# A change to a kernel

A Trainium2 kernel in raw Bass. Each change is traced through the code before it is run; then its result is given, and at the end why.

## The inputs

From the reference program:

~~~python
D_MODEL = 1024
BATCH = 1
SEQ = 256
DEPTH = 1
MIX_WIDTH = D_MODEL
FNET_WIDTH = MIX_WIDTH // 2
FNET_GROUPS = 4
FNET_GROUP_DIM = FNET_WIDTH // FNET_GROUPS
HEAD_DIM = 64
N_Q_HEADS = (MIX_WIDTH - FNET_WIDTH) // HEAD_DIM
N_KV_HEADS = 2
GQA_GROUP = N_Q_HEADS // N_KV_HEADS
ATTN_WIDTH = N_Q_HEADS * HEAD_DIM
KV_WIDTH = N_KV_HEADS * HEAD_DIM
IN_WIDTH = FNET_WIDTH + ATTN_WIDTH + 2 * KV_WIDTH
D_FF = 2752
GRID_W = 64
AXIS_DIM = HEAD_DIM // 2
ROPE_THETA = 10000.0
Q_BLOCK = 128
EPS = 1e-6
DEPTH_2 = 2
N_A = DEPTH_2 // 2
N_B = DEPTH_2 - N_A
CONV_W = 3
N_HEADS = 8
HEAD_DIM_2 = D_MODEL // N_HEADS
BLOCK = 256
TOPK = 3
Q_CHUNK = 32
ROT_DIM = HEAD_DIM_2 // 4
ROPE_THETA_2 = 500000.0
MEM_LEN = 256
MEM_HEADS = 4
MEM_HEAD_DIM = D_MODEL // MEM_HEADS
D_FF_2 = ((8 * D_MODEL + 3 * 256 - 1) // (3 * 256)) * 256
_drawn_inputs = setup_inputs
def setup_inputs(seed=0):
    out = dict(first_inputs(seed))
    for name, value in second_inputs(seed + 1).items():
        if name != "x":
            out[name + "_2"] = value
    return out
def setup_inputs(seed=0):
    import zlib
    import numpy as np
    out = dict(_drawn_inputs(seed))
    spreads = {}
    factors = {'fnet_b': 2.73,
     'q_norm': 8.0,
     'k_norm': 8.0,
     'norm_mem_2': 8.0,
     'norm_memkv_2': 8.0,
     'norm_ffn_2': 3.566,
     'norm_final_2': 2.799,
     'kv_norm_2': 8.0}
    for name, (base, spread) in spreads.items():
        noise = np.random.default_rng([zlib.crc32(name.encode()), seed]).standard_normal(out[name].shape)
        drawn = base * np.exp(spread * noise) if base else spread * noise
        out[name] = __import__('jax').numpy.asarray(drawn.astype(out[name].dtype))
    for name, factor in factors.items():
        out[name] = (out[name] * factor).astype(out[name].dtype)
    return out
~~~

## The kernel

This version passes the check below. Parts that the changes do not touch are left out, as marked.

~~~python
from contextlib import ExitStack
import numpy as np
import concourse.bass as bass
from concourse import mybir
F32 = mybir.dt.float32
F32R = mybir.dt.float32r
I32 = mybir.dt.int32
ALU = mybir.AluOpType
ACT = mybir.ActivationFunctionType
AX = mybir.AxisListType
P = 128
S = 256
D = 1024
KB = D // P
KP = KB // 2
NT = S // P
TILE = 16
RING = 3
FF = 22
WARM = 12
LAST = 2752 % P
EPS = 1e-6
GQ_DIM, MEM_DIM, MOBA_DIM = 64, 256, 128
GQ_HEADS = 10
# ... lines 25 to 39 left out
FIRST, COUNT = {}, {}
_t = 0
for _name, _n in STREAM:
    FIRST[_name], COUNT[_name] = _t, _n
# ... lines 44 to 59 left out
PAIR, OUT, EMPTIED, REST, RESTS, TAKEN = {}, {}, {}, {}, [], {}
# ... lines 61 to 64 left out
        PAIR[_name, _j] = _p
# ... lines 66 to 102 left out
def columns(table):
    at, out = 0, {}
# ... lines 105 to 111 left out
SUMS = ["x0", "mem", "mix", "ffn2", "mix0", "mem0", "ffn0", "mix1", "mem1", "ffn1", "final"]
SUM = {n: i for i, n in enumerate(SUMS)}
FOLDED = [n for n in SUMS if n not in ("mix0", "final")]
FOLD = {n: i for i, n in enumerate(FOLDED)}
# ... lines 116 to 133 left out
def program(nc, weights, x_t, mem_t, vectors, consts, fourier, fnet_w, positions, out_t):
    ctx = ExitStack()
    with ctx:
        def sb(name, shape, dt=F32):
            return ctx.enter_context(nc.sbuf_tensor(name, shape, dt))
        def sem(name):
            return ctx.enter_context(nc.semaphore(name))
        raw = [sb(f"raw{i}", [P, TILE, P]) for i in range(RING)]
        wt = [sb(f"wt{i}", [P, 2, TILE, P], F32R) for i in range(RING)]
        x = sb("x", [P, KB, S])
        work = sb("work", [P, KB, S])
# ... lines 145 to 147 left out
        q_t = sb("q_t", [P, KB, S])
# ... lines 149 to 152 left out
        ones = sb("ones", [P, P])
# ... lines 154 to 166 left out
        root = sb("root", [P, 3, 2 * GQ_HEADS])
        table_s = sb("table_s", [P, NT])
        col_x = sb("col_x", [P, NT])
# ... lines 170 to 183 left out
        bank = ctx.enter_context(nc.psum_tensor("bank", [P, 8, 2 * S], F32))
        acc = [bank[:, 4 + i, :].rearrange("p (a s) -> p a s", a=2) for i in range(4)]
        stat = acc[3]
        feat, seq = (bank[:, 2 * B + i, :].rearrange("p (a s) -> p a s", a=2) for i in range(2))
        def pair_banks(name, j):
            return bank[:, 2 * PAIR[name, j]:2 * PAIR[name, j] + 2, :]
        def v(name, i=0):
            if name == "gain2":
                return gain2[:, i:i + 1]
            a = VCOL[name][0] + i
            return vec[:, a:a + 1]
# ... lines 195 to 197 left out
        def both(t, n=2, rows=P):
# ... lines 199 to 202 left out
            return slice(2 * b, 2 * b + 2)
        landed = [sem(f"weights_landed{i}") for i in range(RING)]
        start_landed = [sem(f"start_landed{i}") for i in range(KP + 2 * (RING - 1))]
        start_hi, start_lo = sem("start_hi"), sem("start_lo")
        x_landed = [sem(f"x_landed{b}") for b in range(KP)]
        vec_landed, mem_landed, const_landed = sem("vec_landed"), sem("mem_landed"), sem("const_landed")
        fourier_landed = sem("fourier_landed")
        ones_set, pads_set = sem("ones_set"), sem("pads_set")
        weight_hi, weight_lo = sem("weight_hi"), sem("weight_lo")
        tile_done = sem("tile_done")
        taken, rest_copied, drained, copied_out = sem("taken"), sem("rest_copied"), sem("drained"), sem("copied_out")
# ... lines 214 to 219 stand in the diff
        linked = sem("linked")
        trig_ready, trig_done = sem("trig_ready"), sem("trig_done")
        qk_squared, qk_sum, qk_root, qk_spread, qk_normed, qk_done = (
            sem(n) for n in ("qk_squared", "qk_sum", "qk_root", "qk_spread", "qk_normed", "qk_done"))
        v_turned, v_copied = sem("v_turned"), sem("v_copied")
        f_feat, f_feat_copied, f_seq, f_seq_copied, f_out, f_rounded, f_split = (
            sem(n) for n in ("f_feat", "f_feat_copied", "f_seq", "f_seq_copied", "f_out", "f_rounded", "f_split"))
        a_scores, a_max, a_exp, a_probs, a_turned, a_turned_copied, a_out, a_rounded, a_split = (
            sem(n) for n in ("a_scores", "a_max", "a_exp", "a_probs", "a_turned", "a_turned_copied", "a_out",
                             "a_rounded", "a_split"))
        z_whole, tap_begun, tap_whole, tap_scaled = (sem(n) for n in ("z_whole", "tap_begun", "tap_whole", "tap_scaled"))
        y_whole, y_rounded, y_split = sem("y_whole"), sem("y_rounded"), sem("y_split")
        x_scaled = sem("x_scaled")
        head_turned = sem("head_turned")
        out_gained, out_ready, stored = sem("out_gained"), sem("out_ready"), sem("stored")
        EMPTIES = {"added": added, "drained": drained, "copied_out": copied_out, "taken": taken}
# ... lines 236 to 240 left out
        def landings(t):
            n = 0
            for u in range(t % RING, t + 1, RING):
# ... lines 244 to 265 left out
        def _(sp):
# ... lines 267 to 274 left out
            def tiles(t0, t1):
                for t in range(t0, t1):
                    sp.wait_ge(weight_lo, t - RING + 1)
                    sp.dma_start(raw[t % RING][:], weights[t]).then_inc(landed[t % RING], 16)
            def down_tiles(n):
                t0 = FIRST[f"down{n}"]
                for i in range(FF // 2):
                    slot = (t0 + i) % RING
                    sp.wait_ge(weight_lo, t0 + i - RING + 1)
# ... lines 284 to 306 left out
            for b in range(KP):
                sp.wait_ge(out_ready, b + 1)
                sp.dma_start(out_t[:, pair(b), :], work[:, pair(b), :]).then_inc(stored, 16)
            sp.wait_ge(stored, 16 * KP)
        @block.gpsimd
        def _(pool):
            pool.memset(ones[:], 1.0).then_inc(ones_set, 1)
            pool.memset(weigh[:, :, 0:1], 1.0).then_inc(ones_set, 1)
            pool.memset(z_s[:, :, 0:2], 0.0).then_inc(pads_set, 1)
            def conv():
                pool.wait_ge(spread_taken, SUM["mix0"] + 1)
# ... lines 318 to 324 left out
            for i, name in enumerate(FOLDED):
                for b in range(1, KP):
                    pool.wait_ge(squared, KP * SUM[name] + b + 1)
                    if b > 1:
                        pool.wait_ge(folded, KP * i + b - 1)
                    pool.tensor_tensor(work[:, 0:2, :], work[:, 0:2, :], work[:, pair(b), :], ALU.add).then_inc(folded, 1)
                pool.wait_ge(folded, KP * i + KP - 1)
                pool.tensor_tensor(work[:, 0, :], work[:, 0, :], work[:, 1, :], ALU.add).then_inc(folded, 1)
# ... lines 333 to 335 left out
        def _(pe):
            def with_hi(out, hi, a, first):
                return pe.matmul(out, hi, a.rearrange("p a s -> p (a s)"), start=first, stop=False, skip_group_check=True)
            def with_rest(out, lo, a, last):
                return pe.matmul(out[:, S:2 * S], lo, a[:, 0, :], start=False, stop=last, skip_group_check=True)
            def square_tile(t, out, a, ready=None, beside={}, in_parts=False, ks=(0, KB), ms=2, cuts=(), narrow=False):
                w = wt[t % RING]
                for k0, k1 in zip((ks[0], *cuts), (*cuts, ks[1])):
                    if k0 == 0 and not in_parts:
                        pe.wait_ge(weight_hi, t + 1)
                    for k in range(k0, k1):
# ... lines 347 to 351 left out
                        for m in range(ms):
                            if narrow:
                                for i in range(2):
                                    pe.matmul(out[:, m, 0:S], w[:, 0, m * KB + k, :], a[:, k, i, :], start=k == i == 0, stop=False,
                                              skip_group_check=True)
# ... lines 357 to 360 left out
                    for k in range(k0, k1):
                        for m in range(ms):
                            home = out[:, m, 0:S] if narrow else out[:, m, S:2 * S]
                            mm = pe.matmul(home, w[:, 1, m * KB + k, :], a[:, k, 0, :], start=False, stop=k == KB - 1,
                                           skip_group_check=True)
                if ks[1] == KB:
                    mm.then_inc(tile_done, 1)
            def narrow_values(t, out, a, w, beside, ks):
# ... lines 369 to 380 left out
                for k in range(*ks):
                    for n in range(NT):
                        mm = pe.matmul(o[n], a[:, k, 0, tok[n]], w[:, 1, :, k, :], start=False, stop=k == KB - 1, skip_group_check=True)
                if ks[1] == KB:
                    mm.then_inc(tile_done, 1)
            def value_tile(t, out, a, beside={}, ks=(0, KB), narrow=False):
# ... lines 387 to 394 left out
                for k in range(*ks):
                    if k in beside:
                        beside[k]()
                    for n in range(NT):
                        pe.matmul(o[n], a[:, k, 0, tok[n]], w[:, :, :, k, :], start=k == 0, stop=False, skip_group_check=True)
                for k in range(*ks):
                    for n in range(NT):
                        mm = pe.matmul(o[n][:, 1], a[:, k, 1, tok[n]], w[:, 0, :, k, :], start=False, stop=k == KB - 1,
                                       skip_group_check=True)
                if ks[1] == KB:
                    mm.then_inc(tile_done, 1)
            def operand(name):
                return lambda k: [(split_done, KP * OPERAND[name] + k // 2 + 1)] if k % 2 == 0 else []
            def emptied(name, j):
                if EMPTIED[name, j]:
                    by, count = EMPTIED[name, j]
                    pe.wait_ge(EMPTIES[by], count)
            def banks_for(name, j, fresh=True):
                if fresh:
                    emptied(name, j)
                return pair_banks(name, j)
            def sums(name, ks=None):
                pe.wait_ge(ones_set, 2)
                if SUM[name]:
# ... lines 419 to 429 stand in the diff
                    for n in range(NT):
                        mm = pe.matmul(at[:, 0, cols * n:cols * (n + 1)], work[:, k, n * P:(n + 1) * P],
                                       weigh[:, k, 0:cols], start=k == 0 and n == 0, stop=k == blocks[-1], skip_group_check=True)
                if not ks or ks[1] == len(blocks):
                    mm.then_inc(summed, 1)
            def spread_diagonal(count, half, at=stat):
                pe.wait_ge(factor, count)
                for t in range(NT):
                    mm = pe.matmul(at[:, half, t * P:(t + 1) * P], ones[:], diag[:, t, :], start=True, stop=True)
                mm.then_inc(spread, 1)
            def spread_factor(name):
                spread_diagonal(DIAG[name], 1, acc[0] if name == "final" else stat)
            def norm(name, start=False):
                if start:
                    return {1: {7: lambda: sums(name)}, 2: {5: lambda: spread_factor(name)}}
                if name not in DIAG:
                    return {1: {5: lambda: sums(name)}}
                return {1: {5: lambda: sums(name)}, 2: {1: lambda: spread_factor(name)}}
            def gate_up(n, name):
                phase = f"gu{n}"
                t0 = FIRST[phase]
                for j in range(FF):
                    ready = operand(name) if j == 0 else None
                    in_parts = n == 0 and j < RING
# ... lines 454 to 458 left out
                    square_tile(t0 + j, banks_for(phase, j), xn, ready=ready, in_parts=in_parts,
                                beside=norm(name, n == 0).get(j, {}), ms=1 if j == FF - 1 and n < 2 else 2,
                                cuts=((2, 4, 6) if j == 0 else (4,)) if in_parts else (6,) if j == 0 else ())
            def down(n_ffn, norm_name, beside={}):
                name = f"down{n_ffn}"
                t0 = FIRST[name]
                def run(i, half0, d, ks, ms):
                    w = wt[(t0 + i) % RING]
                    blocks = [(8 * half0 + 4 * n + m, k, m, bank[:, 2 * PAIR[name, 2 * d + m // 2] + m % 2, :],
                               slice(0, LAST if k == FF - 1 and n_ffn < 2 else P))
                              for n, k in enumerate(ks) for m in ms]
                    for at, k, m, out, r in blocks:
                        with_hi(out, w[r, 0, at, :], h[r, k], k == 0)
                    if ks[0] % 4 == 2 * d and ms[0] == 0:
                        pe.wait_ge(weight_lo, t0 + i + 1)
                    for at, k, m, out, r in blocks:
                        mm = with_rest(out, w[r, 1, at, :], h[r, k], k == FF - 1)
# ... lines 476 to 481 stand in the diff
                    emptied(name, 2 * d)
                    emptied(name, 2 * d + 1)
                for i in range(FF // 2):
                    if i in beside:
                        beside[i]()
                    pe.wait_ge(weight_hi, t0 + i + 1)
                    if i == 0:
                        pass_begins(0)
                    if i <= FF // 4:
                        pe.wait_ge(h_split, FF * n_ffn + min(4 * i + 4, FF))
                    if i < FF // 4:
                        mm = run(i, 0, 0, range(4 * i, 4 * i + 4), range(4))
                    elif i == FF // 4:
                        run(i, 0, 0, (FF - 2, FF - 1), range(4))
                        pass_begins(1)
                        mm = run(i, 1, 1, (0, 1), range(4))
                    elif i < FF // 2 - 1:
# ... lines 499 to 505 stand in the diff
                    k0, k1 = ks or (BEGUN.get(name, {}).get(b, 0), KB)
                    square_tile(FIRST[name] + b, banks_for(name, b, k0 == 0), h, ready=ready if b < 2 else None, ks=(k0, k1),
                                cuts=(6,) if b == 0 and k0 < 6 < k1 else ())
            def part(kind, j, ks=(0, KB), **more):
                what = PARTS[kind][j][0]
                t, out = FIRST[kind] + j, banks_for(kind, j, ks[0] == 0)
                if kind == "moba":
                    src = h[:, KB:2 * KB] if what == "q" else mn if what == "m" else xn
                else:
                    src = xn if what == "q" else mn
                if what == "v":
                    value_tile(t, out, src, ks=ks, beside=more.get("beside", {}), narrow=kind in NARROW)
                else:
                    square_tile(t, out, src, ks=ks, narrow=kind in NARROW, **more)
            def pieces(kind, n, i, ready):
                for j, k0, k1 in PIECES[kind][n][i]:
                    if j in (O0, O1):
                        residual(OUTPUT[kind], ready, j[1], j[1] + 1, (k0, k1))
                    else:
                        part(kind, j, ks=(k0, k1))
            def grouped_attention(ready):
                halves = [slice(i * GQ_DIM, (i + 1) * GQ_DIM) for i in range(2)]
                def scores(p):
# ... lines 529 to 531 left out
                    for t in range(NT):
                        for i, rows in enumerate(halves):
                            mm = pe.matmul(acc[i][:, t, :], q_t[rows, p, t * P:(t + 1) * P], gk_t[rows, :], start=True, stop=True)
                    mm.then_inc(a_scores, 2)
                def turn(u):
# ... lines 537 to 539 left out
                    for t in range(NT):
                        for kt in range(NT):
                            mm = pe.transpose(acc[2][:, kt, t * P:(t + 1) * P], probs[u % 2][:, t, kt * P:(kt + 1) * P], c("ident"))
                    mm.then_inc(a_turned, 1)
                scores(0)
                for p in range(4):
# ... lines 546 to 557 left out
                    for kt in range(NT):
                        for i, rows in enumerate(halves):
                            mm = pe.matmul(acc[3][rows, 0, :], v_s[:, kt, rows], probs_t[i][:, kt, :],
                                           start=kt == 0, stop=kt == NT - 1, skip_group_check=True)
                    mm.then_inc(a_out, 2)
                pieces("gqa", 3, 3, ready)
                residual(OUTPUT["gqa"], ready)
            def attention(kind, ready):
                u0, units = UNIT0[kind], plan(kind)
                def scores(n):
# ... lines 568 to 573 left out
                    for t in range(NT):
                        keys = (t + 1) * P if a["causal"] else S
                        for i in range(len(a["q"])):
                            mm = pe.matmul(acc[u % 2][:, t, 0:keys], a["q"][i][:, t * P:(t + 1) * P],
                                           a["k"][i][:, 0:keys], start=i == 0, stop=i == len(a["q"]) - 1)
                    mm.then_inc(a_scores, 1)
# ... lines 580 to 584 left out
                for n, a in enumerate(units):
# ... lines 586 to 589 left out
                    for t in range(NT):
                        for kt in range(t + 1 if a["causal"] else NT):
                            mm = pe.transpose(acc[2][:, kt, t * P:(t + 1) * P], probs[u % 2][:, t, kt * P:(kt + 1) * P],
                                              c("ident"))
                    mm.then_inc(a_turned, 1)
# ... lines 595 to 600 left out
                    for i, val in enumerate(a["v"]):
                        for kt in range(NT):
                            q0 = kt * P if a["causal"] else 0
                            mm = pe.matmul(acc[3][:, i, q0:S], val[:, kt, :], probs_t[u % 2][:, kt, q0:S],
                                           start=kt == 0, stop=kt == NT - 1, skip_group_check=True)
                    mm.then_inc(a_out, 1)
# ... lines 607 to 615 left out
            def head_sums():
                pe.wait_ge(qk_squared, 3)
                for t in range(NT):
                    for b in range(GQ_HEADS // 2):
                        at = GQ_HEADS * t + 2 * b
                        mm = pe.matmul(stat[:, 0, at:at + 2], qk_sq[b][:, t * P:(t + 1) * P], c("head_ones"),
                                       start=True, stop=True)
                mm.then_inc(qk_sum, 1)
            def head_factors():
                pe.wait_ge(qk_root, 1)
                for i in range(GQ_HEADS):
                    b, rows = i // 2, slice(i % 2 * GQ_DIM, (i % 2 + 1) * GQ_DIM)
                    for t in range(NT):
                        at = GQ_HEADS * t + i
                        mm = pe.matmul(acc[(b + 1) // 2][rows, (b + 1) % 2, t * P:(t + 1) * P],
                                       root[:, 1, at:at + 1].to_broadcast([P, GQ_DIM]), c("ident"), start=True, stop=True)
                    if i in (1, 5, 9):
                        mm.then_inc(qk_spread, 1)
            def feature_sums(g):
# ... lines 635 to 637 left out
                for n in range(NT):
                    mm = pe.matmul(feat[:, n, :], work[:, g, n * P:(n + 1) * P], dft_feature, start=True, stop=True)
                mm.then_inc(f_feat, 1)
# ... lines 641 to 645 left out
            for n in range(NT):
                mm = pe.transpose(acc[3][:, 0, n * P:(n + 1) * P], gv_t[:, n * P:(n + 1) * P], c("ident"))
            mm.then_inc(v_turned, 1)
            part("gqa", 0, ks=(0, 2))
            for g in range(4):
# ... lines 651 to 654 left out
                for n in range(NT):
                    pe.matmul(seq[:, 0, :], f_s[:, n, 0:P], dft_cos[:, n, :], start=n == 0, stop=False)
                    mm = pe.matmul(seq[:, 0, :], f_s[:, n, P:2 * P], dft_sin[:, n, :], start=False, stop=n == NT - 1)
                mm.then_inc(f_seq, 1)
# ... lines 659 to 666 left out
                pe.matmul(acc[3][:, 1, :], f_w[:, g, :], probs_t[g % 2][:, 0, :], start=True, stop=True).then_inc(f_out, 1)
            grouped_attention(lambda k: [(f_split, 4)] if k == 0 else [(a_split, UNIT0["gqa"] + 2 * (k - 3))] if k >= 4 else [])
            gate_up(1, "ffn2")
            down(1, "ffn2")
            for j in range(COUNT["conv_in"]):
                square_tile(FIRST["conv_in"] + j, banks_for("conv_in", j), xn, ready=operand("mix0") if j == 0 else None,
                            beside={2: {1: lambda: spread_factor("mix0")}, 3: {1: lambda: spread_diagonal(DIAG["mix0 first"], 0)}}.get(j, {}))
                if j == 0:
                    sums("mix0")
            for ks in ((0, 6), (6, KB)):
                for b in range(2):
                    residual("conv_out", lambda k: [(y_split, k // 2 + 1)], b, b + 1, ks)
            residual("conv_out", None, 2)
            def memory_attention(layer):
                kind = f"mem{layer}"
                first = PARTS[kind].index(("q", 0))
                for j in range(AHEAD[kind]):
                    part(kind, j, **(dict(ready=operand(kind)) if j == first else {}), beside=norm(kind).get(j - first, {}))
                attention(kind, lambda k: [(a_split, UNIT0[kind] + k // 2 + 1)])
            memory_attention(0)
            gate_up(2, "ffn0")
            down(2, "ffn0")
            for j in range(AHEAD["moba"]):
                part("moba", j, **({0: dict(ready=operand("kv")), 3: dict(ready=operand("mix1"))}.get(j, {})),
                     beside=norm("mix1").get(j, {}))
# ... lines 692 to 699 stand in the diff
            act.dma_start(vec[:], vectors).then_inc(vec_landed, 16)
            act.wait_ge(ones_set, 2)
            act.activation(small[:, 0, 0, :], ones[:, 0:NT], ACT.Copy)
            def split(t):
                if t >= TILES:
                    return
                act.wait_ge(landed[t % RING], landings(t))
                act.wait_ge(tile_done, t - RING + 1)
                act.activation(wt[t % RING][:, 0], raw[t % RING][:], ACT.Copy).then_inc(weight_hi, 1)
            def after(t):
                split(t + RING)
            def rest(name, j, col=None, factors=0):
                i, src = REST[name, j], pair_banks(name, j)[:, :, S:2 * S]
                act.wait_ge(tile_done, FIRST[name] + j + 1)
                if i >= 3:
                    out_of(act, *RESTS[i - 3])
                if col is None:
                    act.activation(rest_s[i % 3][:], src, ACT.Copy).then_inc(rest_copied, 1)
                else:
                    act.wait_ge(factor, factors)
                    for n in range(NT):
                        e = act.activation(rest_s[i % 3][:, n, :], src[:, n, :], ACT.Copy, scale=col[:, n:n + 1])
                    e.then_inc(rest_copied, 1)
            def rest_part(kind, j):
                what, i = PARTS[kind][j]
                if kind == "moba":
                    src = pair_banks(kind, j)
                    if what == "q":
                        act.wait_ge(tile_done, FIRST[kind] + j + 1)
                        act.activation(q_t[:, pair(i), :], src[:, :, 0:S], ACT.Copy).then_inc(copied_out, 1)
                    elif what == "v":
                        act.wait_ge(tile_done, FIRST[kind] + j + 1)
# ... lines 732 to 743 left out
            def square_pair(b, src):
                act.activation(work[:, pair(b), :], src[:, pair(b), :], ACT.Square).then_inc(squared, 1)
            def stream_pair(b, write, gain, name):
                act.wait_ge(added, KP * ADD[write] + b + 1)
                if gain:
                    round_pair(b, x, gain, xn)
                if b == 0:
                    act.wait_ge(summed, SUM[name])
# ... lines 752 to 757 left out
            def gate_up(n):
                phase = f"gu{n}"
                t0 = FIRST[phase]
                for j in range(FF):
# ... lines 762 to 773 left out
                    act.wait_ge(whole, FF * n + j + 1)
                    act.activation(h[0:rows, j, 0, :], gate, ACT.Copy).then_inc(h_rounded, 1)
                    if n == 0 and 3 <= j < 3 + KP:
                        if j == 3:
                            act.wait_ge(mem_landed, 16)
                            act.wait_ge(summed, SUM["mem"])
                        square_pair(j - 3, mem)
            def down(n, gain, name, at_3=None):
                write = f"down{n}"
                t0 = FIRST[write]
                for i in range(FF // 2 - 2):
                    after(t0 + i)
                    if i == 2 and at_3:
                        at_3()
                    if i in (6, 7):
                        stream_pair(i - 6, write, gain, name)
                after(t0 + FF // 2 - 2)
                stream_pair(2, write, gain, name)
                if gain:
                    stream_pair(3, write, gain, name)
                    after(t0 + FF // 2 - 1)
                    return
                for k, told, count in ((KB - 2, six_added, 1), (KB - 1, added, KP * ADD[write] + KP)):
                    act.wait_ge(told, count)
                    act.activation(work[:, k, :], x[:, k, :], ACT.Square).then_inc(squared, 1)
            def exponential_table():
                act.activation(table_s[:], ones[:, 0:NT], ACT.Exp)
            def grouped_attention():
# ... lines 802 to 809 left out
                def turned(u):
# ... lines 811 to 813 left out
                    act.activation(probs_t[u % 2], acc[2], ACT.Copy).then_inc(a_turned_copied, 1)
# ... lines 815 to 817 left out
                for p in range(4):
# ... lines 819 to 828 left out
                    act.activation(h[:, 4 + p, 0, :], acc[3][:, 0, :], ACT.Copy).then_inc(a_rounded, 2)
# ... lines 830 to 832 left out
            def attention(kind):
# ... lines 834 to 854 left out
                for n, a in enumerate(units):
# ... lines 856 to 860 left out
                    if a["causal"]:
                        act.activation(probs_t[u % 2][:, 0, :], acc[2][:, 0, :], ACT.Copy)
                        act.activation(probs_t[u % 2][:, 1, P:S], acc[2][:, 1, P:S], ACT.Copy).then_inc(a_turned_copied, 1)
                    else:
                        act.activation(probs_t[u % 2], acc[2], ACT.Copy).then_inc(a_turned_copied, 1)
# ... lines 866 to 873 left out
                    act.activation(h[a["rows"], b0:b1, 0, :], acc[3][a["rows"], 0:b1 - b0, :], ACT.Copy).then_inc(a_rounded, 1)
                later(len(units) - 1)
            def start(i, tile, k0, k1, whole_tile):
                act.wait_ge(start_landed[i], 16)
                act.activation(rows_of(wt[tile][:, 0], k0, k1), rows_of(raw[tile][:], k0, k1),
                               ACT.Copy).then_inc(weight_hi if whole_tile else start_hi, 1)
# ... lines 880 to 903 left out
            def features_copied(g):
# ... lines 905 to 907 left out
                act.activation(probs[g % 2], feat, ACT.Copy).then_inc(f_feat_copied, 1)
# ... lines 909 to 911 left out
            act.activation(v_s[:, :, 0:P], acc[3][:, 0, :].rearrange("p (t d) -> p t d", t=NT), ACT.Copy).then_inc(v_copied, 1)
            for g in range(4):
# ... lines 914 to 916 left out
                act.activation(probs_t[g % 2][:, 0, :], seq[:, 0, :], ACT.Copy).then_inc(f_seq_copied, 1)
# ... lines 918 to 920 left out
                act.activation(h[:, g, 0, :], acc[3][:, 1, :], ACT.Identity, bias=v("fnet_b", g)).then_inc(f_rounded, 1)
# ... lines 922 to 933 left out
            for p in range(KP):
                for m in range(2):
# ... lines 936 to 941 left out
                    act.activation(tap_s[:, m, :], z_s[:, m, 2:S + 2], ACT.Copy, scale=v("conv_w", 2 * KB + k)).then_inc(tap_begun, 1)
# ... lines 943 to 945 left out
                act.activation(h[:, pair(p), 0, :], tap_s, ACT.Copy).then_inc(y_rounded, 1)
# ... lines 947 to 962 left out
            down(2, "kv_norm", "mix1", second_memory_operand)
# ... lines 964 to 966 left out
            for b in range(KP):
                round_pair(b, x, "norm_mix1", h[:, KB:2 * KB])
            for j in range(1, AHEAD["moba"]):
                rest_part("moba", j)
                if j < AHEAD["moba"] - 1:
                    after(FIRST["moba"] + j)
            attention("moba")
            stream("moba_o", "norm_mem1", "mem1")
            after(FIRST["mem1"] - 1)
            ahead("mem1")
            attention("mem1")
# ... lines 978 to 985 stand in the diff
        def _(dve):
            links = [0]
            def link(e):
                links[0] += 1
                e.then_inc(linked, 1)
                dve.wait_ge(linked, links[0])
            def split(t):
                if t >= TILES:
                    return
                dve.wait_ge(weight_hi, t + 1)
                dve.tensor_tensor(wt[t % RING][:, 1], raw[t % RING][:], wt[t % RING][:, 0].bitcast(F32),
                                  ALU.subtract).then_inc(weight_lo, 1)
            def after(t):
                split(t + RING - 1)
            def rest_pair(name, b, src, gain, dst):
                dve.wait_ge(rounded, KP * OPERAND[name] + b + 1)
                for k in range(2 * b, 2 * b + 2):
                    e = dve.scalar_tensor_tensor(dst[:, k, 1, :], src[:, k, :], v(gain, k), dst[:, k, 0, :].bitcast(F32),
                                                 ALU.mult, ALU.subtract)
                e.then_inc(split_done, 1)
            def add(out, home, scale):
                link(dve.scalar_tensor_tensor(home, out[:, :, S:2 * S], scale, home, ALU.mult, ALU.add))
                return dve.scalar_tensor_tensor(home, out[:, :, 0:S], scale, home, ALU.mult, ALU.add)
            def add_pair(write, b, scale):
                if write in DOWNS:
                    dve.wait_ge(acc_done, KP * DOWNS[write] + b + 1)
                else:
                    dve.wait_ge(tile_done, FIRST[write] + b + 1)
                add(pair_banks(write, b), x[:, pair(b), :], scale).then_inc(added, 1)
            def add_final_banks(write, scale, told=None):
# ... lines 1016 to 1025 stand in the diff
                        dve.wait_ge(x_scaled, 3 * (b + 1))
                    add_pair(write, b, 1.0)
                    if b < KP - 1:
                        after(FIRST[write] + b)
                    rest_pair(name, b, x, gain, xn)
            def inverse_root(n, done=None):
                m, y, t = (root[:, i, 0:n] for i in range(3))
                link(dve.tensor_scalar(y.bitcast(I32), m.bitcast(I32), 1, None, ALU.logical_shift_right))
                link(dve.tensor_scalar(y.bitcast(I32), y.bitcast(I32), -1.0, ROOT_GUESS, ALU.mult, ALU.add))
                for step in range(ROOT_STEPS):
                    link(dve.tensor_tensor(t, y, y, ALU.mult))
                    link(dve.scalar_tensor_tensor(t, t, -0.5, m, ALU.mult, ALU.mult))
                    e = dve.scalar_tensor_tensor(y, t, 1.5, y, ALU.add, ALU.mult)
                    if done is not None and step == ROOT_STEPS - 1:
                        e.then_inc(done, 1)
                    else:
                        link(e)
            def on_diagonal(col):
                for t in range(NT):
                    e = dve.tensor_scalar(diag[:, t, :], c("ident"), col[:, t:t + 1], None, ALU.mult)
                e.then_inc(factor, 1)
            def factors(name, col, at=stat):
                dve.wait_ge(summed, SUM[name] + 1)
                link(dve.tensor_scalar(root[:, 0, 0:NT], at[:, 0, 0:NT], 1.0 / D, EPS, ALU.mult, ALU.add))
                inverse_root(NT)
                if name == "final":
                    on_diagonal(root[:, 1, 0:NT])
                elif name in DIAG:
                    link(dve.tensor_copy(col[:], root[:, 1, 0:NT]))
                    on_diagonal(col)
                else:
                    dve.tensor_copy(col[:], root[:, 1, 0:NT]).then_inc(spread_taken, 1)
                    dve.wait_ge(spread_taken, SUM[name] + 1)
            def spread_to(name, r):
                dve.wait_ge(spread, DIAG[name])
                dve.tensor_copy(r[:], stat[:, 1, :]).then_inc(spread_taken, 1)
                dve.wait_ge(spread_taken, SUM[name] + 1)
# ... lines 1063 to 1070 left out
            def scaled(name, j, dst, r):
                if name in NARROW:
                    dve.wait_ge(tile_done, FIRST[name] + j + 1)
# ... lines 1074 to 1077 left out
            def gate_up(n, name):
                phase = f"gu{n}"
                t0 = FIRST[phase]
# ... lines 1081 to 1086 left out
                def scaled_halves(j):
# ... lines 1088 to 1090 left out
                    dve.tensor_tensor(sum_s, pair_banks(phase, j)[:, 0, 0:S], sum_s, ALU.add).then_inc(taken, 1)
# ... lines 1092 to 1096 left out
                def multiplied(j, rows=P):
                    gate, up = (gu_s[j % 3][0:rows, i, :] for i in range(2))
                    dve.wait_ge(gated, FF * n + j + 1)
                    dve.tensor_tensor(gate, gate, up, ALU.mult).then_inc(whole, 1)
                def rest(j, rows=P):
                    dve.wait_ge(h_rounded, FF * n + j + 1)
# ... lines 1103 to 1111 left out
                else:
                    factors(name, col_x)
                    after(t0 + 1)
                    spread_to(name, r_x)
                    scaled_tile(0)
                for j in range(FF):
                    short = n < 2 and j == FF - 1
# ... lines 1119 to 1122 left out
                    if j == 0 or j > 2:
                        after(t0 + max(j, 2))
                    multiplied(j, LAST if short else P)
                    if j:
                        rest(j - 1)
                rest(FF - 1, LAST if n < 2 else P)
            def down(n, gain, name, scale, between={}):
                write = f"down{n}"
                t0 = FIRST[write]
                for i in range(FF // 2 - 1):
                    after(t0 + i)
                    if i in between:
                        between[i]()
                    if i in (6, 7):
# ... lines 1137 to 1142 stand in the diff
                    rest_pair(name, 2, x, gain, xn)
                    rest_pair(name, 3, x, gain, xn)
                after(t0 + FF // 2 - 1)
            def part(kind, j):
                what, i = PARTS[kind][j]
                if OUT[kind, j][0] == "copied_out":
                    return
                of_memory = what == "m" if kind == "moba" else what != "q"
                if what == "v":
                    col, src, at = col_m if of_memory else col_x, pair_banks(kind, j), REST[kind, j]
                    dve.wait_ge(rest_copied, at + 1)
                    for n in range(NT):
                        e = dve.scalar_tensor_tensor(v_s[:, n, 2 * P * i:2 * P * (i + 1)], src[:, n, 0:S], col[:, n:n + 1],
                                                     rest_s[at % 3][:, n, :], ALU.mult, ALU.add)
                    e.then_inc(drained, 1)
                elif what == "q":
                    whole_of(kind, j, q_t[:, pair(i), :], drained)
                else:
                    scaled(kind, j, k_t[:, pair(i), :], (r_m if of_memory else r_x)[:])
            def query_factors(kind):
                for i, sign in enumerate((1.0, -1.0)):
                    e = dve.tensor_scalar(q_scale[:, i, :], col_x[:], sign * SCALE[kind], None, ALU.mult)
                link(e)
            def turn(what, j):
# ... lines 1167 to 1173 left out
                dve.tensor_tensor(head, head, partner, ALU.add).then_inc(head_turned, 1)
            def grouped_attention():
                def maxima(u):
                    top, low = small[:, u % 2, 0, :], small[:, u % 2, 1, :]
                    dve.wait_ge(a_scores, u // 2 * 2 + 2)
                    link(dve.tensor_reduce(top, acc[u % 2], AX.X, ALU.max))
                    dve.tensor_scalar(low, top, -SCALE["gqa"], None, ALU.mult).then_inc(a_max, 1)
# ... lines 1181 to 1210 left out
            def attention(kind):
                u0, units = UNIT0[kind], plan(kind)
                def maxima(n):
                    u, a = u0 + n, units[n]
                    top, low = small[:, u % 2, 0, :], small[:, u % 2, 1, :]
# ... lines 1216 to 1225 left out
                    dve.tensor_tensor(low, top, q_scale[:, 1, :], ALU.mult).then_inc(a_max, 1)
# ... lines 1227 to 1269 left out
            def start(tile, k0, k1, sem_hi, count, sem_lo):
                dve.wait_ge(sem_hi, count)
                dve.tensor_tensor(rows_of(wt[tile][:, 1], k0, k1), rows_of(raw[tile][:], k0, k1),
                                  rows_of(wt[tile][:, 0], k0, k1).bitcast(F32), ALU.subtract).then_inc(sem_lo, 1)
# ... lines 1274 to 1304 left out
            def head_rope(g):
# ... lines 1306 to 1313 left out
                dve.tensor_tensor(part_t, part_t, partner, ALU.add).then_inc(qk_done, 1)
            def group_rest(g):
                dve.wait_ge(f_rounded, g + 1)
                dve.scalar_tensor_tensor(h[:, g, 1, :], acc[3][:, 1, :], v("fnet_b", g), h[:, g, 0, :].bitcast(F32),
                                         ALU.add, ALU.subtract).then_inc(f_split, 1)
            def heads_in(j):
# ... lines 1320 to 1323 left out
                dve.wait_ge(tile_done, FIRST["w_in"] + 1)
# ... lines 1325 to 1351 left out
            def trig():
# ... lines 1353 to 1362 left out
                dve.tensor_scalar(quarter, quarter, -1.0, float(np.pi / 2), ALU.mult, ALU.add).then_inc(trig_ready, 1)
            down(1, "gain2", "mix0", 0.5, {1: trig})
            dve.wait_ge(summed, SUM["mix0"] + 1)
# ... lines 1366 to 1380 left out
            for p in range(KP):
                for m in range(2):
# ... lines 1383 to 1395 left out
                    dve.scalar_tensor_tensor(tap, z[:, 0:S], v("conv_w", k), tap, ALU.mult, ALU.add).then_inc(tap_whole, 1)
# ... lines 1397 to 1439 left out
            part("moba", 0)
# ... lines 1441 to 1444 left out
            part("moba", 1)
            turn("k", 0)
            after(FIRST["moba"] + 2)
            part("moba", 2)
            turn("k", 1)
            part("moba", 3)
            turn("q", 0)
            after(FIRST["moba"] + 3)
            part("moba", 4)
            turn("q", 1)
            attention("moba")
            stream("moba_o", "norm_mem1", "mem1")
            after(FIRST["mem1"] - 1)
            memory_attention("mem1")
            stream("mem_o1", "norm_ffn1", "ffn1")
# ... lines 1460 to 1466 stand in the diff
                dve.tensor_tensor(work[:, pair(b), :], q_t[:, pair(b), :], both(acc[0][:, 1, :]), ALU.mult).then_inc(out_ready, 1)
def column_blocks(w):
    n = w.shape[1] // (2 * P)
    return w.reshape(KB, P, n, 2, P).transpose(2, 1, 3, 0, 4).reshape(n, P, TILE, P)
def row_blocks(w):
    n = w.shape[0] // (2 * P)
    return w.reshape(n, 2, P, KB, P).transpose(0, 2, 1, 3, 4).reshape(n, P, TILE, P)
def gate_up_blocks(gate, up):
    whole = gate.shape[1] // P * P
    both = np.stack([a[:, :whole].reshape(D, -1, P) for a in (gate, up)], axis=2).reshape(D, 2 * whole)
    both = np.concatenate([both, gate[:, whole:], up[:, whole:]], axis=1)
    return column_blocks(np.pad(both, ((0, 0), (0, 2 * FF * P - both.shape[1]))))
def down_blocks(w):
    return row_blocks(np.pad(w, ((0, FF * P - w.shape[0]), (0, 0))))
# ... lines 1481 to 1562 left out
~~~

## The check

Each version is built for the chip and then run in the instruction-level simulator with its race detector on. The run must end, and the outputs must be finite and agree with the reference within bounds. A version can fail by a data race, a semaphore race, a deadlock, NaN or inf, wrong values, a read of memory that it has not written, or a refusal by the build. The simulator fills memory that was never written with NaN and refuses most reads of bytes that still belong to an earlier tile.

## Change 1, to the kernel above

~~~diff
--- before.py
+++ after.py
@@ -214,6 +214,7 @@
         acc_done = sem("acc_done")
         gated, whole, h_rounded, h_split = sem("gated"), sem("whole"), sem("h_rounded"), sem("h_split")
         added, six_added = sem("added"), sem("six_added")
+        halved, lows_taken, mean_whole, root_taken = (sem(n) for n in ("halved", "lows_taken", "mean_whole", "root_taken"))
         rounded, split_done = sem("rounded"), sem("split_done")
         squared, folded, summed = sem("squared"), sem("folded"), sem("summed")
         factor, spread, spread_taken = sem("factor"), sem("spread"), sem("spread_taken")
@@ -419,11 +420,13 @@
                     pe.wait_ge(spread_taken, SUM[name])
                 cols = 2 if name == "mix0" else 1
                 at = acc[0] if name == "final" else stat
-                blocks = [0] if name in FOLD else list(range(KB))
+                blocks = [0] if name in FOLD else [0, 4, 5, 6, 7] if name == "final" else list(range(KB))
                 if name in FOLD:
                     pe.wait_ge(folded, KP * (FOLD[name] + 1))
+                if name == "final":
+                    pe.wait_ge(halved, 1)
                 for k in blocks[slice(*ks) if ks else slice(None)]:
-                    if name not in FOLD and k % 2 == 0:
+                    if name not in FOLD and k % 2 == 0 and (k or name != "final"):
                         pe.wait_ge(squared, KP * SUM[name] + k // 2 + 1)
                     if name == "final" and k == KB - 1:
                         pe.wait_ge(squared, KP * SUM[name] + KP + 1)
@@ -476,6 +479,16 @@
                         if k == FF - 1 and (d, m) in ((0, 1), (0, 3), (1, 1), (1, 2)):
                             mm.then_inc(acc_done, 1)
                     return mm
+                def final_run(i):
+                    w, out = wt[(t0 + i) % RING], bank[:, 2 * PAIR[name, 3] + 1, 0:S]
+                    blocks = [(4 * n + 3, k) for n, k in enumerate(range(FF - 4, FF))]
+                    pe.wait_ge(lows_taken, 1)
+                    for at, k in blocks:
+                        for part in range(2):
+                            pe.matmul(out, w[:, 0, at, :], h[:, k, part, :], start=False, stop=False, skip_group_check=True)
+                    for at, k in blocks:
+                        mm = pe.matmul(out, w[:, 1, at, :], h[:, k, 0, :], start=False, stop=k == FF - 1, skip_group_check=True)
+                    return mm
                 def pass_begins(d):
                     if d:
                         pe.wait_ge(spread_taken, SUM[norm_name] + 1)
@@ -499,7 +512,10 @@
                         mm = run(i, 0, 1, range(4 * i - FF, 4 * i - FF + 4), range(4))
                     else:
                         for m in range(4):
-                            mm = run(i, 0, 1, range(FF - 4, FF), (m,))
+                            if n_ffn == 3 and m == 3:
+                                mm = final_run(i)
+                            else:
+                                mm = run(i, 0, 1, range(FF - 4, FF), (m,))
                     mm.then_inc(tile_done, 1)
             def residual(name, ready, b0=0, b1=KP, ks=None):
                 for b in range(b0, b1):
@@ -692,8 +708,8 @@
             attention("moba", lambda k: [(a_split, UNIT0["moba"] + k + 1)])
             memory_attention(1)
             gate_up(3, "ffn1")
-            down(3, "ffn1", {FF // 2 - 1: lambda: sums("final", (0, 4))})
-            sums("final", (4, KB))
+            down(3, "ffn1", {FF // 2 - 1: lambda: sums("final", (0, 1))})
+            sums("final", (1, 5))
             spread_factor("final")
         @block.scalar
         def _(act):
@@ -978,8 +994,13 @@
             stream("mem_o1", "norm_ffn1", "ffn1")
             after(FIRST["gu3"] - 1)
             gate_up(3)
+            act.activation(table_s[:], ones[:, 0:NT], ACT.Sqrt)
             down(3, None, "final")
-            for k in range(KB):
+            for k in range(KB - 2):
+                act.activation(q_t[:, k, :], x[:, k, :], ACT.Copy, scale=v("norm_final", k))
+            act.wait_ge(mean_whole, 1)
+            act.activation(root[:, 1, 0:NT], root[:, 0, 0:NT], ACT.Sqrt).then_inc(root_taken, 1)
+            for k in range(KB - 2, KB):
                 e = act.activation(q_t[:, k, :], x[:, k, :], ACT.Copy, scale=v("norm_final", k))
             e.then_inc(out_gained, 1)
         @block.vector
@@ -1016,10 +1037,14 @@
                 out = pair_banks(write, KP - 1)
                 dve.wait_ge(acc_done, KP * DOWNS[write] + KP)
                 e = add(out[:, 0:1], x[:, KB - 2:KB - 1, :], scale)
+                home, final = x[:, KB - 1:KB, :], out[:, 1:2]
                 if told:
                     e.then_inc(told, 1)
+                    dve.wait_ge(tile_done, FIRST[write] + FF // 2)
+                    dve.scalar_tensor_tensor(home, final[:, :, 0:S], scale, home, ALU.mult, ALU.add).then_inc(added, 1)
+                    return
                 dve.wait_ge(tile_done, FIRST[write] + FF // 2)
-                add(out[:, 1:2], x[:, KB - 1:KB, :], scale).then_inc(added, 1)
+                add(final, home, scale).then_inc(added, 1)
             def stream(write, gain, name):
                 for b in range(KP):
                     if write == "conv_out":
@@ -1137,6 +1162,13 @@
                         add_pair(write, i - 6, scale)
                     if i in (7, 8) and gain:
                         rest_pair(name, i - 7, x, gain, xn)
+                if not gain:
+                    dve.wait_ge(squared, KP * SUM[name] + 2)
+                    link(dve.tensor_tensor(work[:, 0:2, :], work[:, 0:2, :], work[:, 2:4, :], ALU.add))
+                    dve.tensor_tensor(work[:, 0, :], work[:, 0, :], work[:, 1, :], ALU.add).then_inc(halved, 1)
+                    home, low = x[:, KB - 1, :], bank[:, 2 * PAIR[write, 3] + 1, S:2 * S]
+                    dve.wait_ge(tile_done, t0 + FF // 2 - 1)
+                    dve.scalar_tensor_tensor(home, low, scale, home, ALU.mult, ALU.add).then_inc(lows_taken, 1)
                 add_pair(write, 2, scale)
                 add_final_banks(write, scale, None if gain else six_added)
                 if gain:
@@ -1460,7 +1492,15 @@
             after(FIRST["gu3"] - 1)
             gate_up(3, "ffn1")
             down(3, None, "final", 1.0)
-            factors("final", col_x, acc[0])
+            m, y, t = (root[:, i, 0:NT] for i in range(3))
+            dve.wait_ge(summed, SUM["final"] + 1)
+            dve.tensor_scalar(m, acc[0][:, 0, 0:NT], 1.0 / D, EPS, ALU.mult, ALU.add).then_inc(mean_whole, 1)
+            dve.wait_ge(root_taken, 1)
+            link(dve.reciprocal(y, y))
+            link(dve.tensor_tensor(t, y, y, ALU.mult))
+            link(dve.scalar_tensor_tensor(t, t, -0.5, m, ALU.mult, ALU.mult))
+            link(dve.scalar_tensor_tensor(col_x[:], t, 1.5, y, ALU.add, ALU.mult))
+            on_diagonal(col_x)
             dve.wait_ge(spread, DIAG["final"])
             dve.wait_ge(out_gained, 1)
             for b in range(KP):
~~~

### Trace

1. The diff in order.
 - Four new semaphores: `halved, lows_taken, mean_whole, root_taken`.
 - PE `sums`: for "final", blocks become `[0, 4, 5, 6, 7]` behind `halved`, and the first `squared` wait goes.
 - PE `final_run`: tile i=10, m=3 of down 3 accumulates all three products in columns 0:S of the last bank.
 - The last branch of PE `down` picks it for `n_ffn == 3 and m == 3`.
 - PE calls: `sums("final", (0, 1))`, then `(1, 5)`.
 - ACT: a Sqrt into `table_s` before down 3. Later q_t blocks 0..5 are scaled, then a Sqrt from `root[:, 0]` to `root[:, 1]`, then blocks 6, 7.
 - DVE `add_final_banks`: block 7 gets only its 0:S half when `told`.
 - DVE `down`: folds work[0:4] into work[0] and adds the low half of block 7 early.
 - DVE end: `factors("final")` is replaced by mean, reciprocal and one Newton step into `col_x`.

2. Semaphores. Each new name is incremented once, by one engine, and waited for at 1, so no other increment can meet a wait. The visible list stays well below 256.

3. Fold of squares. SUM["final"] = 10 and KP = 4, so DVE waits for `squared` ≥ 42, which is pairs 0 and 1. ACT performs those in `stream_pair` at i=6 and 7; its square line is left out, but the old `sums` counted on the same values. The first add writes work[0:2] from work[0:4] and is linked. The second reads work[0] and work[1] and writes work[0]. PE reads work[0] only after `halved`. "final" is not in FOLDED, so Pool does not touch these bytes.

4. Sums by hand. `blocks[0:1]` is [0], with start=True at n=0 only. n=1 writes column 1, whose bit was just cleared, so it overwrites. `blocks[1:5]` is [4, 5, 6, 7]: k=4 waits for 43, k=6 for 44, k=7 for 45. ACT supplies 43 from pair 2, 44 from block 6 after `six_added`, and 45 from block 7 after `added`. stop falls at k=7, and ks[1] = 5 = len(blocks) gives the `summed` increment. The (0, 1) call gives none. All eight blocks are counted exactly once.

5. Could `halved` deadlock with PE at i=10? DVE issues it after its loop 0..9. That loop needs `acc_done` from tile i=5, and weight_hi up to t0+11. ACT's `after(t0+7)` splits tile t0+10 after tile_done ≥ t0+8. All of this precedes PE's i=10, so PE finds it reachable.

6. `lows_taken`. DVE waits for tile_done ≥ t0+10, meaning tiles i=0..9 are done. Pass d=1 has then run k=0,1 at i=5, 2..5 at i=6, and up to 14..17 at i=9. The low half of block 7 holds k=0..17. PE takes k=18..21 at i=10 and does m=0, 1, 2 first, while m=3 waits for `lows_taken`. DVE's condition was met by tile 9, so there is no cycle.

7. Bank conflict during that read? DVE reads bank `2 * PAIR[write, 3] + 1`. PE meanwhile writes the two banks of pair 2, the even bank of pair 3, and bank 4 for the sums, which is even. None is the odd bank being read. The page "PSUM — Partial Sum Buffer" of the Trainium skill allows a synchronised read of a partial sum within a group. The later matmuls skip the group check, and the DVE read leaves the written bits alone.

8. Arithmetic of `final_run`. `run` uses `at = 4 * n + m` with half0=0, giving 3, 7, 11, 15 for k=18..21, and `4 * n + 3` gives the same. hi·a0 and hi·a1 go to 0:S, then lo·a0. The bits of 0:S are set from earlier tiles and start=False, so each adds. In the old form hi·a1 and lo·a0 went to S:2S, and DVE added both halves at the same scale. The total is therefore equal apart from rounding order. `w[:, 1]` needs weight_lo: the m=0 call has ks[0]=18, 18 % 4 = 2 = 2·d, so it waited. All P rows apply for n_ffn=3. The name `part` is local to `final_run`.

9. Increments in that tile. `acc_done` comes at (1,1) and (1,2), both still in `run`. `tile_done` is attached to the returned last matmul. No count is lost.

10. x[:, 7] across DVE instructions. The low add writes it; the high add reads it later. Is there an unordered read after write on the deep DVE pipeline? The high add waits for tile_done ≥ t0+11, which PE gives only after `lows_taken`, incremented by the low add. That chain closes the dependency. `added` still gets four increments, so ACT's square of block 7 sees the complete value.

11. Does the moved low add delay pair 2 in a harmful way? `add_pair(write, 2)` needs acc_done from m=1, and PE reaches that without DVE. ACT's third pair waits for that add. PE's second sums call comes after the whole tile. The order is acyclic.

12. Root exchange. DVE writes `root[:, 0]` and increments `mean_whole`. ACT has finished q_t 0..5, waits, writes `root[:, 1, 0:NT]` and increments `root_taken`, then DVE takes the reciprocal in place. Previous DVE uses of root ended in linked or waited instructions. PE's earlier use of root was in the grouped heads, long before. ACT reaches the wait after squaring block 7, so `summed` does not depend on anything behind it.

13. Newton: t = y², t = -0.5·t·m, col_x = (t + 1.5)·y, which is y(1.5 − 0.5·m·y²). Every reader follows a link. The ScalarE page of the Trainium skill measures sqrt at 58 ULP at most over [1,2) and advises Sqrt with VectorE's reciprocal, which is this form. m ≥ EPS, so no division by zero arises. The loose start is corrected by the step.

14. Sqrt warm-up: `ones` was waited for earlier on ACT, and `table_s` is only a destination, also for Exp. Exp in attention is finished by then, and the needed table load is inserted in any case.

15. Tail. `on_diagonal(col_x)` increments `factor` once, as `factors` did. diag's earlier reads were closed through `spread`. PE writes acc[0] half 1 after `factor`, which follows DVE's read of bank 4 half 0. The output waits for `spread` and `out_gained`, the latter on block 7's scaling. work is overwritten after PE's reads.

16. Weighing. The riskiest new access is DVE's mid-accumulation read of block 7's low half, closed by `dve.wait_ge(tile_done, t0 + FF // 2 - 1)` on one side and `pe.wait_ge(lows_taken, 1)` on the other. No fault was found in the printed lines; left-out parts of `stream_pair` and the slot tables keep some doubt. The forecast is that the version passes.

Verdict before the run: it passes the check (chance of passing: 88 in 100).

### Result

The version passed the check.

## Why change 1 passed

A near version failed with a data race:

~~~text
PsumBankConflict: PSUM bank conflict (core 0): DVE READ(bank) and the earlier PE WRITE(bank) both use PSUM bank 3, partitions 0-31, and nothing orders them: the earlier instruction is PE instruction #7178 and engine DVE is only synchronized with PE instructions through #7174.
Prior Instruction I-8764 :  PE Matmult out=[dt.float32@bank_set+1536:[[4096, 128], [1, 256]]] in=[dt.float32r@h_set+10752:[[11264, 128], [1, 256]], dt.float32r@wt0_set+1920:[[4096, 128], [1, 128]]] start_tensor_calc=False stop_tensor_calc=True tile_size=(128, 128) tile_position=(0, 0)  update:S[tile_done]++1
[cut]
~~~

From that version to this one (the hunks that bear on the fault; one other is left out):

~~~diff
--- before.py
+++ after.py
@@ -481,15 +481,12 @@
                     return mm
                 def final_run(i):
-                    w, out = wt[(t0 + i) % RING], bank[:, 2 * PAIR[name, 3] + 1, :]
-                    ks = range(FF - 4, FF)
-                    for n, k in enumerate(ks):
-                        with_rest(out, w[:, 1, 4 * n + 3, :], h[:, k], False)
-                    for n, k in enumerate(ks):
-                        mm = pe.matmul(out[:, S:2 * S], w[:, 0, 4 * n + 3, :], h[:, k, 1, :], start=False, stop=k == FF - 1,
-                                       skip_group_check=True)
-                    mm.then_inc(lows_done, 1)
-                    for n, k in enumerate(ks):
-                        mm = pe.matmul(out[:, 0:S], w[:, 0, 4 * n + 3, :], h[:, k, 0, :], start=False, stop=k == FF - 1,
-                                       skip_group_check=True)
+                    w, out = wt[(t0 + i) % RING], bank[:, 2 * PAIR[name, 3] + 1, 0:S]
+                    blocks = [(4 * n + 3, k) for n, k in enumerate(range(FF - 4, FF))]
+                    pe.wait_ge(lows_taken, 1)
+                    for at, k in blocks:
+                        for part in range(2):
+                            pe.matmul(out, w[:, 0, at, :], h[:, k, part, :], start=False, stop=False, skip_group_check=True)
+                    for at, k in blocks:
+                        mm = pe.matmul(out, w[:, 1, at, :], h[:, k, 0, :], start=False, stop=k == FF - 1, skip_group_check=True)
                     return mm
                 def pass_begins(d):
@@ -1044,6 +1041,4 @@
                 if told:
                     e.then_inc(told, 1)
-                    dve.wait_ge(lows_done, 1)
-                    link(dve.scalar_tensor_tensor(home, final[:, :, S:2 * S], scale, home, ALU.mult, ALU.add))
                     dve.wait_ge(tile_done, FIRST[write] + FF // 2)
                     dve.scalar_tensor_tensor(home, final[:, :, 0:S], scale, home, ALU.mult, ALU.add).then_inc(added, 1)
@@ -1172,4 +1167,7 @@
                     link(dve.tensor_tensor(work[:, 0:2, :], work[:, 0:2, :], work[:, 2:4, :], ALU.add))
                     dve.tensor_tensor(work[:, 0, :], work[:, 0, :], work[:, 1, :], ALU.add).then_inc(halved, 1)
+                    home, low = x[:, KB - 1, :], bank[:, 2 * PAIR[write, 3] + 1, S:2 * S]
+                    dve.wait_ge(tile_done, t0 + FF // 2 - 1)
+                    dve.scalar_tensor_tensor(home, low, scale, home, ALU.mult, ALU.add).then_inc(lows_taken, 1)
                 add_pair(write, 2, scale)
                 add_final_banks(write, scale, None if gain else six_added)
~~~

The easiest place to break is the last bank of down 3. DVE reads its half S:2S while PE still has k=18..21 for that block to accumulate. In the near version PE incremented `lows_done` on its fourth hi·a1 matmul and went straight on to four matmuls into 0:S of the same bank, while DVE read S:2S after `dve.wait_ge(lows_done, 1)`. The columns differ, but the bank does not. The message fits: bank 3, PE #7178 at offset 1536 = 3 × 512, with `tile_done`, is four instructions after #7174, the last one DVE was synchronized with. That #7174 carries `lows_done` and that the DVE read is the low add are likely, since the message prints neither.

This version orders both sides. `dve.wait_ge(tile_done, t0 + FF // 2 - 1)` holds the read until tiles 0..9 have left the bank, and `pe.wait_ge(lows_taken, 1)` holds PE's return until the read has completed. All remaining products then go to 0:S, and DVE reads that half after `t0 + 11` on `tile_done`, so no term is lost.

The PSUM page and the message agree on the rule: two engines must be ordered by bank × quadrant, not by address.

The trace in hindsight. The forecast was right. Steps 6 and 7 decided it: they bound DVE's low read between `tile_done` and `lows_taken` and compared banks; step 8 showed that no product is dropped.
Step 11 is false: "PE reaches that without DVE". At i=10 PE first needs `halved` and, in the m=0 run, `weight_lo` ≥ t0+11, both from DVE. DVE issues both before the low add, so no cycle follows.
Step 13 is false: "which is this form". The page gives the reciprocal followed by Sqrt; the code does Sqrt first.
Steps 3 and 16 lean on left-out lines of `stream_pair`. The pass settles that doubt for the simulator; a chip is not run.

To carry over. When an engine reads part of a PSUM bank in the middle of an accumulation, check that the writer's next matmul into any column of that bank waits for the read, not only that the read waits for its own columns.
